# Start-up rework: idle transposes to warm the TensorEngine, first x block loaded from the ScalarEngine queue, reordered first weight splits

A Trainium2 kernel in raw Bass, reviewed for correctness before it was run.

## The reference

~~~python
import jax, jax.numpy as jnp
from jax import lax
import numpy as np
D_MODEL = 2048
BATCH = 1
SEQ = 256
DEPTH = 2
HEAD_DIM = 64
A_Q_HEADS = D_MODEL // (2 * HEAD_DIM)
A_KV_HEADS = 2
A_WINDOW = 128
B_HEADS = D_MODEL // (2 * HEAD_DIM)
C_HEADS = D_MODEL // HEAD_DIM
C_PAIRS = ((128, 1), (512, 4), (2048, 16))
BLOCK = 128
D_FF = ((8 * D_MODEL // 3 + 255) // 256) * 256
N_EVEN = (DEPTH + 1) // 2
N_ODD = DEPTH // 2
EVEN_IN = (A_Q_HEADS + 2 * A_KV_HEADS + 3 * B_HEADS) * HEAD_DIM
EVEN_OUT = (A_Q_HEADS + B_HEADS) * HEAD_DIM
ODD_IN = 3 * C_HEADS * HEAD_DIM
ODD_OUT = C_HEADS * HEAD_DIM
RMS_EPS = 1e-6
kernel_name = 'hybrid_swa_sink_stickbreak_dilated'
def rmsnorm(x, gain):
    xf = x.astype(jnp.float32)
    y = xf * lax.rsqrt(jnp.mean(xf * xf, axis=-1, keepdims=True) + RMS_EPS)
    return (y * gain.astype(jnp.float32)).astype(x.dtype)
def alibi_slopes(n):
    return jnp.exp2(-8.0 * jnp.arange(1, n + 1, dtype=jnp.float32) / n)
def band_blocks(t):
    b, g, l, h, dh = t.shape
    nb = l // BLOCK
    tp = jnp.pad(t, ((0, 0), (0, 0), (BLOCK, 0), (0, 0), (0, 0)))
    prev = tp[:, :, :l].reshape(b, g, nb, BLOCK, h, dh)
    cur = t.reshape(b, g, nb, BLOCK, h, dh)
    return jnp.concatenate([prev, cur], axis=3)
def band_geometry(nb):
    i = jnp.arange(BLOCK)[:, None]
    j = jnp.arange(2 * BLOCK)[None, :]
    dist = i + BLOCK - j
    key_pos = jnp.arange(nb)[:, None] * BLOCK - BLOCK + jnp.arange(2 * BLOCK)[None, :]
    return dist, key_pos >= 0
def swa_sink_attention(q, k, v, sinks, slopes):
    b, s, hq, dh = q.shape
    hkv = k.shape[2]
    grp = hq // hkv
    nb = s // BLOCK
    qb = q.reshape(b, nb, BLOCK, hkv, grp, dh)
    kb = band_blocks(k[:, None])[:, 0]
    vb = band_blocks(v[:, None])[:, 0]
    sc = jnp.einsum('bnqhgd,bnkhd->bnhgqk', qb, kb).astype(jnp.float32) * dh ** -0.5
    dist, kvalid = band_geometry(nb)
    valid = (dist >= 0) & (dist < A_WINDOW) & kvalid[:, None, :]
    sc = sc - slopes.reshape(hkv, grp, 1, 1) * dist.astype(jnp.float32)
    sc = jnp.where(valid[:, None, None], sc, -jnp.inf)
    sink = sinks.astype(jnp.float32).reshape(hkv, grp)[..., None]
    m = jnp.maximum(sc.max(-1), sink)
    p = jnp.exp(sc - m[..., None])
    den = p.sum(-1) + jnp.exp(sink - m)
    o = jnp.einsum('bnhgqk,bnkhd->bnqhgd', p, vb) / jnp.moveaxis(den, -1, 2)[..., None]
    return o.reshape(b, s, hq * dh).astype(q.dtype)
def stick_breaking_attention(q, k, v):
    b, s, h, dh = q.shape
    nb = s // BLOCK
    qt = q.transpose(0, 2, 1, 3)
    kt = k.transpose(0, 2, 1, 3)
    vt = v.transpose(0, 2, 1, 3)
    key_pos = jnp.arange(s)
    def one_block(n):
        qb = lax.dynamic_slice_in_dim(qt, n * BLOCK, BLOCK, axis=2)
        z = jnp.einsum('bhqd,bhkd->bhqk', qb, kt).astype(jnp.float32) * dh ** -0.5
        q_pos = n * BLOCK + jnp.arange(BLOCK)
        causal = key_pos[None, :] < q_pos[:, None]
        log_keep = jnp.where(causal, jax.nn.log_sigmoid(-z), 0.0)
        between = lax.cumsum(log_keep, axis=3, reverse=True) - log_keep
        w = jnp.where(causal, jnp.exp(jax.nn.log_sigmoid(z) + between), 0.0)
        return jnp.einsum('bhqk,bhkd->bhqd', w, vt)
    o = lax.map(one_block, jnp.arange(nb))
    return o.transpose(1, 0, 3, 2, 4).reshape(b, s, h * dh).astype(q.dtype)
def dilated_branch(q, k, v, slopes, window, dilation):
    b, s, h, dh = q.shape
    l = s // dilation
    lp = -(-l // BLOCK) * BLOCK
    nb = lp // BLOCK
    def by_residue(t):
        t = t.reshape(b, l, dilation, h, dh).transpose(0, 2, 1, 3, 4)
        return jnp.pad(t, ((0, 0), (0, 0), (0, lp - l), (0, 0), (0, 0)))
    qb = by_residue(q).reshape(b, dilation, nb, BLOCK, h, dh)
    kb = band_blocks(by_residue(k))
    vb = band_blocks(by_residue(v))
    sc = jnp.einsum('bgnqhd,bgnkhd->bgnhqk', qb, kb).astype(jnp.float32) * dh ** -0.5
    dist, kvalid = band_geometry(nb)
    valid = (dist >= 0) & (dist <= window // dilation) & kvalid[:, None, :]
    sc = sc - slopes[:, None, None] * (dist * dilation).astype(jnp.float32)
    sc = jnp.where(valid[:, None], sc, -jnp.inf)
    m = sc.max(-1)
    p = jnp.exp(sc - m[..., None])
    den = p.sum(-1)
    num = jnp.einsum('bgnhqk,bgnkhd->bgnqhd', p, vb)
    def back(t):
        t = t.reshape((b, dilation, lp) + t.shape[4:])[:, :, :l]
        t = jnp.moveaxis(t, 1, 2)
        return t.reshape((b, s) + t.shape[3:])
    return back(num), back(jnp.moveaxis(m, -1, 3)), back(jnp.moveaxis(den, -1, 3))
def dilated_mixture(q, k, v, slopes):
    b, s, h, dh = q.shape
    branches = [dilated_branch(q, k, v, slopes, w, d) for (w, d) in C_PAIRS]
    m_all = jnp.stack([br[1] for br in branches])
    wts = jnp.exp(m_all - m_all.max(0))
    num = wts[0][..., None] * branches[0][0]
    den = wts[0] * branches[0][2]
    for idx in range(1, len(branches)):
        num = num + wts[idx][..., None] * branches[idx][0]
        den = den + wts[idx] * branches[idx][2]
    out = num / den[..., None]
    return out.reshape(b, s, h * dh).astype(q.dtype)
def swiglu(h, w_gate, w_up, w_down):
    return (jax.nn.silu(h @ w_gate) * (h @ w_up)) @ w_down
def setup_inputs(seed: int = 0) -> dict:
    key = jax.random.key(seed)
    ks = jax.random.split(key, 15)
    def normal(k, shape, scale):
        return jax.random.normal(k, shape, jnp.float32) * scale
    out_scale = (2.0 * DEPTH) ** -0.5
    return {
        'x': normal(ks[0], (BATCH, SEQ, D_MODEL), 1.0),
        'attn_norm': 1.0 + normal(ks[1], (DEPTH, D_MODEL), 0.1),
        'ffn_norm': 1.0 + normal(ks[2], (DEPTH, D_MODEL), 0.1),
        'even_w_in': normal(ks[3], (N_EVEN, D_MODEL, EVEN_IN), D_MODEL ** -0.5),
        'even_q_norm': 1.0 + normal(ks[4], (N_EVEN, HEAD_DIM), 0.1),
        'even_k_norm': 1.0 + normal(ks[5], (N_EVEN, HEAD_DIM), 0.1),
        'even_sinks': normal(ks[6], (N_EVEN, A_Q_HEADS), 0.5),
        'even_w_out': normal(ks[7], (N_EVEN, EVEN_OUT, D_MODEL), EVEN_OUT ** -0.5 * out_scale),
        'odd_w_in': normal(ks[8], (N_ODD, D_MODEL, ODD_IN), D_MODEL ** -0.5),
        'odd_q_norm': 1.0 + normal(ks[9], (N_ODD, HEAD_DIM), 0.1),
        'odd_k_norm': 1.0 + normal(ks[10], (N_ODD, HEAD_DIM), 0.1),
        'odd_w_out': normal(ks[11], (N_ODD, ODD_OUT, D_MODEL), ODD_OUT ** -0.5 * out_scale),
        'ffn_w_gate': normal(ks[12], (DEPTH, D_MODEL, D_FF), D_MODEL ** -0.5),
        'ffn_w_up': normal(ks[13], (DEPTH, D_MODEL, D_FF), D_MODEL ** -0.5),
        'ffn_w_down': normal(ks[14], (DEPTH, D_FF, D_MODEL), D_FF ** -0.5 * out_scale),
    }
def reference(x, attn_norm, ffn_norm, even_w_in, even_q_norm, even_k_norm, even_sinks,
              even_w_out, odd_w_in, odd_q_norm, odd_k_norm, odd_w_out,
              ffn_w_gate, ffn_w_up, ffn_w_down):
    b, s, _ = x.shape
    slopes_a = alibi_slopes(A_Q_HEADS)
    slopes_c = alibi_slopes(C_HEADS)
    split_even = (A_Q_HEADS * HEAD_DIM,
                  (A_Q_HEADS + A_KV_HEADS) * HEAD_DIM,
                  (A_Q_HEADS + 2 * A_KV_HEADS) * HEAD_DIM,
                  (A_Q_HEADS + 2 * A_KV_HEADS + B_HEADS) * HEAD_DIM,
                  (A_Q_HEADS + 2 * A_KV_HEADS + 2 * B_HEADS) * HEAD_DIM)
    for i in range(DEPTH):
        j = i // 2
        h = rmsnorm(x, attn_norm[i])
        if i % 2 == 0:
            proj = h @ even_w_in[j]
            qa, ka, va, qb, kb, vb = jnp.split(proj, split_even, axis=-1)
            qa = rmsnorm(qa.reshape(b, s, A_Q_HEADS, HEAD_DIM), even_q_norm[j])
            ka = rmsnorm(ka.reshape(b, s, A_KV_HEADS, HEAD_DIM), even_k_norm[j])
            va = va.reshape(b, s, A_KV_HEADS, HEAD_DIM)
            oa = swa_sink_attention(qa, ka, va, even_sinks[j], slopes_a)
            ob = stick_breaking_attention(qb.reshape(b, s, B_HEADS, HEAD_DIM),
                                          kb.reshape(b, s, B_HEADS, HEAD_DIM),
                                          vb.reshape(b, s, B_HEADS, HEAD_DIM))
            mixed = jnp.concatenate([oa, ob], axis=-1) @ even_w_out[j]
        else:
            proj = h @ odd_w_in[j]
            qc, kc, vc = jnp.split(proj, 3, axis=-1)
            qc = rmsnorm(qc.reshape(b, s, C_HEADS, HEAD_DIM), odd_q_norm[j])
            kc = rmsnorm(kc.reshape(b, s, C_HEADS, HEAD_DIM), odd_k_norm[j])
            vc = vc.reshape(b, s, C_HEADS, HEAD_DIM)
            mixed = dilated_mixture(qc, kc, vc, slopes_c) @ odd_w_out[j]
        x = x + mixed
        h = rmsnorm(x, ffn_norm[i])
        x = x + swiglu(h, ffn_w_gate[i], ffn_w_up[i], ffn_w_down[i])
    return x
_drawn_inputs = setup_inputs
def setup_inputs(seed=0):
    import zlib
    import numpy as np
    out = dict(_drawn_inputs(seed))
    spreads = {}
    factors = {'even_q_norm': 6.21,
     'even_k_norm': 5.646,
     'even_sinks': 23.683,
     'odd_q_norm': 4.162,
     'odd_k_norm': 4.096}
    for name, (base, spread) in spreads.items():
        noise = np.random.default_rng([zlib.crc32(name.encode()), seed]).standard_normal(out[name].shape)
        drawn = base * np.exp(spread * noise) if base else spread * noise
        out[name] = __import__('jax').numpy.asarray(drawn.astype(out[name].dtype))
    for name, factor in factors.items():
        out[name] = (out[name] * factor).astype(out[name].dtype)
    return out
~~~

## The kernel before

This version passed the check below.

Parts that the change does not touch are left out, as marked.

~~~python
from contextlib import ExitStack, contextmanager
import numpy as np
import concourse.bass as bass
from concourse import mybir
F32 = mybir.dt.float32
F32R = mybir.dt.float32r
U16 = mybir.dt.uint16
ALU = mybir.AluOpType
ACT = mybir.ActivationFunctionType
AX_X = mybir.AxisListType.X
P = 128
HD = 64
GROUP = 8
NB = 512
CHUNK = 4 * NB
HALF = CHUNK // 2
RAW = 4
SPLIT = 4
AHEAD = 3
EPS = 1e-6
NEG = -1e30
PLAIN_Q, PLAIN_K = -1, -2
S384 = 3 * P
PAIRS = GROUP // 2
FOUR = (0, 1, 2, 3)
GROUPS_A = ((4, 7, 11, 14, 17, 21, 24, 27, 31, 34, 37), (0, 1, 2, 3, 4, 5, 6, 7), 3, 7)
FIRST_B = ((39, 42, 45, 48, 51, 54), FOUR, 2, 0)
SLOTS24 = ((1, 5, 9, 13, 17, 21), FOUR, 2, 6)
TURN_A = (7, 9, 11, 12, 14, 16, 17, 19)
TURN24 = (5, 7, 9, 11)
class Count:
    def __init__(self):
        self.c, self.per, self.i = 0, 0, None
    def past(self, n):
# ... lines 35 to 44 left out
class Counts:
    def __init__(self):
        self.half = Count()
        self.chunk = Count()
        self.x = Count()
        self.xT = Count()
        self.rms = Count()
        self.norm = Count()
        self.qkT = Count()
        self.pair = Count()
        self.hT = Count()
        self.kt = Count()
        self.sets = [Count(), Count()]
    @contextmanager
    def loop(self, eng, rounds, sets=(0, 0), **per):
        known = {"half": self.half, "chunk": self.chunk, "norm": self.norm, "qkT": self.qkT, "pair": self.pair,
                 "hT": self.hT, "kt": self.kt}
        every = [(v, per.get(k, 0)) for k, v in known.items()] + list(zip(self.sets, sets))
        start = [v.c for v, _ in every]
        with eng.Fori(0, rounds) as i:
            for v, k in every:
                v.i, v.per = (i, k) if k else (None, 0)
# ... lines 67 to 111 left out
def decoder_kernel(nc, widths, x_in, attn_norm, ffn_norm, even_w_in, even_q_norm, even_k_norm, even_sinks,
                   even_w_out, odd_w_in, odd_q_norm, odd_k_norm, odd_w_out, w_gate, w_up, w_down,
                   consts, bias_in, out):
    _, SEQ, D = x_in.shape
    FF = w_gate.shape[2]
    MT = SEQ // P
    KT = D // P
    JB = D // NB
    FB = FF // NB
    FK = FF // P
    NA = even_sinks.shape[1]
    NC = D // HD
    CG = NC // GROUP
    assert MT == 2 and KT == 16 and JB == 4 and NA == 2 * GROUP and FF % NB == 0
    AQ, AK = NA * HD, 2 * HD
# ... lines 127 to 130 left out
    BIG = ("b_keep", "b_mask", "tri", "ones")
    CONSTS = len(widths) - 1 - len(BIG) + 8 + 1
    HALVES = 4 + 8 * 8 + 2 * 4 * 8 + 3 * CG * 8 + 2 * (2 * FB * 8 + FK * 2)
    BQ = AQ + 2 * AK
    with ExitStack() as ctx:
        def sb(name, shape, dt, stack=ctx):
            return stack.enter_context(nc.sbuf_tensor(name, shape, dt))
        def sem(name):
            return ctx.enter_context(nc.semaphore(name))
# ... lines 140 to 155 left out
        oT_lo = sb("oT_lo", [P, KT, SEQ], F32R)
        q_nat = sb("q_nat", [P, MT, NB], F32)
        k_nat = sb("k_nat", [P, MT, NB], F32)
        v_nat = sb("v_nat", [P, MT, NB], F32)
# ... lines 160 to 174 left out
        msq = sb("msq", [P, MT], F32)
        rstd = sb("rstd", [P, MT], F32)
        hsum = sb("hsum", [P, MT * GROUP], F32)
        hrstd = sb("hrstd", [P, MT * GROUP], F32)
        smax = sb("smax", [P, 2, 2], F32)
        nmax = sb("nmax", [P, 2, 2], F32)
        den = sb("den", [P, 2, 2], F32)
        sink_e = sb("sink_e", [P, 2, 2], F32)
        rden = sb("rden", [P, 2, 2], F32)
        acc = [ctx.enter_context(nc.psum_tensor(f"acc{i}", [P, NB], F32)) for i in range(4)]
        work_all = ctx.enter_context(nc.psum_tensor("work", [P, 4, NB], F32))
        work = [work_all[:, i, :] for i in range(4)]
        down_bank = [work[0:2], acc[0:2], work[2:4], acc[2:4]]
        raw_loaded = [sem(f"raw_loaded{i}") for i in range(RAW)]
        first_loaded = sem("first_loaded")
        const_loaded = sem("const_loaded")
        big_loaded = sem("big_loaded")
        x_loaded = [sem(f"x_loaded{j}") for j in range(JB)]
        gain_loaded = sem("gain_loaded")
        bias_loaded = [sem(f"bias_loaded{i}") for i in range(2)]
        hi_ready = sem("hi_ready")
        lo_ready = sem("lo_ready")
        half_used = sem("half_used")
        acc_free = [sem(f"acc_free{i}") for i in range(2)]
        gainT_done = sem("gainT_done")
        gains_ready = sem("gains_ready")
        x_ready = sem("x_ready")
        xT_done = sem("xT_done")
        xhi_ready = sem("xhi_ready")
        xT_ready = sem("xT_ready")
        sumsq_ready = sem("sumsq_ready")
# ... lines 206 to 241 left out
        result_ready = sem("result_ready")
        stored = sem("stored")
        def xT_banks(j, pair):
            return (work[0:2], work[2:4], acc[0:2])[j % 2 if pair is None else pair]
        def heads_view(t):
            return t.rearrange("p m (h d) -> p (m h) d", d=HD)
        k_dup = k_nat[:, 0, :].rearrange("p (m n) -> p m n", m=MT)
        def score_banks(j, kind):
            b0 = 0 if kind == "soft" else 2 * (j % 2)
            return work_all[:, b0:b0 + 2, 0:S384]
        def out_banks(j, kind):
            b0 = 2 if kind == "soft" else 2 * (j % 2)
            return work_all[:, b0:b0 + 2, S384:NB]
        def both(t):
            return t.unsqueeze(1).broadcast_to([P, 2, S384])
        def taken_out(eng, n):
            for free, taken in zip(acc_free, n.sets):
                if taken.past(1):
                    eng.wait_ge(free, taken.value())
        def walk(eng, e):
            n = Counts()
            e.n = n
            norm_a = e.norm_a
            def half(**what):
                e.half(**what)
                n.half.c += 1
            def evacuate(dst, acc_set):
                e.evacuate(dst, acc_set)
                n.sets[acc_set].c += 1
            def xT(gain, j, needs=None, pair=None):
                e.xT(gain, j, needs, pair)
                n.xT.c += 1
            def norm_b(t):
                e.norm_b(t)
                n.norm.c += 1
            def qkT(src, dst, gain):
                e.qkT(src, dst, gain)
                n.qkT.c += 1
            def attend(slots, k, kind, kt0, layer_c=None, kv=None):
                for what, j, gone in steps_at(slots, k, kind):
                    e.attend(what, j, gone, kind, kt0, layer_c, kv)
                if k == slots[0][-1] + 1:
                    n.pair.c += sum(v is not None for v in slots[1])
            def block(acc_set, src=(xT_hi, xT_lo), extra=None, first=False, added=None):
                x0 = n.xT.c // JB * JB if n.xT.c % JB else n.xT.c - JB
                for k in range(8):
                    half(src=src, kts=(2 * k, 2 * k + 1), acc_set=acc_set, start=k == 0, stop=k == 7,
# ... lines 289 to 303 left out
            def out_projection(gain, kind, layer_c):
# ... lines 305 to 308 left out
                for j in range(JB):
                    for cc in range(last):
                        half(src=src, kts=(2 * cc, 2 * cc + 1), acc_set=j % 2, start=cc == 0, stop=cc == last - 1,
                             needs=(oT_ready, p0 + 2 * cc + 2))
                        if k == 0 and kind == "stick":
                            qkT(q_nat, qT, PLAIN_Q)
                            qkT(k_nat, kT, PLAIN_K)
                        attend(SLOTS24, k, kind, 3 * 4, layer_c)
                        k += 1
                    e.partial(acc[2 * (j % 2):2 * (j % 2) + 2], j)
                    n.sets[j % 2].c += 1
                x0 = n.x.c
                for j in range(JB):
# ... lines 322 to 325 left out
                    if j >= 1:
                        xT(gain, j - 1, x0 + j)
            def feed_forward(layer):
                x0 = n.x.c
                def with_gate(k):
                    if k == 1:
                        xT(2 + layer, 3, x0)
                    rms(k - 2)
                block(0, extra=with_gate, first=True, added=x0 - 1)
# ... lines 335 to 347 left out
                def ff_block(j, extra=None):
                    block(0, extra=lambda k: hidden(j, k))
                    e.gate(0)
                    n.sets[0].c += 1
# ... lines 352 to 354 left out
                def stage(kt, slot):
                    e.stage(kt, slot)
                    n.kt.c += 1
                with n.loop(eng, FB - 2, half=16, sets=(1, 1), hT=1) as j:
                    ff_block(j)
                ff_block(FB - 2, lambda k: stage(0, 0) if k == 5 else None)
                def rows(at, tiles=4, start=False):
                    for t in range(tiles):
# ... lines 363 to 369 left out
                rows(0, start=True)
                with n.loop(eng, FK // 4 - 2, half=8, kt=4) as j:
                    rows(j * 4 + 4)
                rows(FK - 4, tiles=2)
# ... lines 374 to 376 left out
                half(down=0, stage=3, stop=True)
                down_residual(0)
                down_residual(1)
                half(down=1, stage=2)
                if layer == 0:
                    xT(1, 0, x0 + 2, pair=2)
                half(down=1, stage=3, stop=True)
                down_residual(2)
                if layer == 0:
                    xT(1, 1, x0 + 2, pair=0)
                else:
                    down_residual(3)
            e.begin()
            xT(0, 0)
            e.first_split(0)
            xT(0, 1)
            for k in range(1, AHEAD):
                e.first_split(k)
            def with_a_queries(k):
                if k in (1, 3):
                    xT(0, 2 + k // 2)
                rms(k - 3)
            block(1, extra=with_a_queries, first=True)
            evacuate(q_nat, 1)
            for k in range(4):
                half(src=(xT_hi, xT_lo), kts=range(4 * k, 4 * k + 4), acc_set=0, start=k == 0, stop=k == 3,
                     width=2 * P)
                if k == 2:
                    norm_a(q_nat)
            e.evacuate_kv(0)
            n.sets[0].c += 1
            def layer0(t):
                if t == 0:
                    norm_b(q_nat)
                if t == 1:
                    norm_a(k_dup)
                if t == 2:
                    norm_b(k_dup)
                if t == 3:
                    qkT(k_dup, kT, 1)
                    qkT(q_nat, qT, 0)
                attend(GROUPS_A, t, "soft", 0, 0, 0)
                if t == 10:
                    norm_a(q_nat)
                if t == 13:
                    norm_b(q_nat)
                if t == 15:
                    qkT(q_nat, qT, 0)
                if t == 17:
                    evacuate(q_nat, 0)
                if t == 38:
                    qkT(q_nat, qT, PLAIN_Q)
                    qkT(k_nat, kT, PLAIN_K)
                    evacuate(v_nat, 0)
                attend(FIRST_B, t, "stick", 8)
            block(1, extra=layer0)
            evacuate(q_nat, 1)
            block(0, extra=lambda k: layer0(8 + k))
            block(1, extra=lambda k: layer0(16 + k))
            evacuate(k_nat, 1)
            block(0, extra=lambda k: layer0(24 + k))
            block(1, extra=lambda k: layer0(32 + k))
            evacuate(q_nat, 1)
            block(0, extra=lambda k: layer0(40 + k))
            evacuate(k_nat, 0)
            block(1, extra=lambda k: layer0(48 + k))
            evacuate(v_nat, 1)
            out_projection(2, "stick", None)
            feed_forward(0)
            x0 = n.x.c
            def with_queries(k):
                if k == 0:
                    down_residual(3, 1)
                if k == 1:
                    xT(1, 2, x0, pair=1)
                if k == 3:
                    xT(1, 3, x0 + 1, pair=0)
                rms(k - 2)
            block(0, extra=with_queries, first=True)
            evacuate(q_nat, 0)
            block(1, extra=lambda k: norm_a(q_nat) if k == 1 else norm_b(q_nat) if k == 3 else None)
            evacuate(k_nat, 1)
            block(0, extra=lambda k: norm_a(k_nat) if k == 1 else norm_b(k_nat) if k == 3 else None)
            evacuate(v_nat, 0)
            qkT(q_nat, qT, 2)
            qkT(k_nat, kT, 3)
            def group(g, b):
                slope0 = g * GROUP + NA
                def at(t):
                    attend(SLOTS24, t, "soft", g * 4, slope0)
                    if t in (12, 19):
                        norm_a(q_nat if t == 12 else k_nat)
                    if t in (16, 22):
                        norm_b(q_nat if t == 16 else k_nat)
                    if t == 21:
                        qkT(q_nat, qT, 2)
                block(b, extra=at)
                evacuate(q_nat, b)
                block(1 - b, extra=lambda k: at(8 + k))
                evacuate(k_nat, 1 - b)
                block(b, extra=lambda k: at(16 + k))
                evacuate(v_nat, b)
                qkT(k_nat, kT, 3)
            for g in range(CG - 1):
                group(g, (g + 1) % 2)
            out_projection(3, "soft", NA + (CG - 1) * GROUP)
            feed_forward(1)
        def nothing(*args, **named):
            return None
        class Steps:
            def __init__(self, begin=nothing, first_split=nothing, half=nothing, evacuate=nothing,
                         evacuate_kv=nothing, xT=nothing, norm_a=nothing, norm_b=nothing, qkT=nothing,
                         attend=nothing, partial=nothing, residual=nothing, down_residual=nothing,
                         squares=nothing, rms=nothing, gate=nothing, up=nothing, hidden_words=nothing,
                         hidden_turn=nothing, hidden=nothing, stage=nothing):
                self.n, self.begin, self.first_split = None, begin, first_split
                self.half, self.evacuate, self.evacuate_kv, self.xT = half, evacuate, evacuate_kv, xT
                self.norm_a, self.norm_b, self.qkT, self.attend = norm_a, norm_b, qkT, attend
                self.partial, self.residual, self.down_residual = partial, residual, down_residual
                self.squares, self.rms = squares, rms
                self.gate, self.up, self.hidden, self.stage = gate, up, hidden, stage
                self.hidden_words, self.hidden_turn = hidden_words, hidden_turn
        block = ctx.enter_context(nc.Block())
        @block.sync
        def _(sp):
            n = Counts()
            def chunk(src, tiles=None):
                if n.chunk.past(RAW):
                    sp.wait_ge(lo_ready, n.chunk.value(1 - RAW, unit=2))
                s = n.chunk.slot(RAW)
                dst = raw[:, s, :]
                if tiles:
                    dst = dst.rearrange("p (t n) -> p t n", t=tiles)
                sp.dma_start(dst, src).then_inc(raw_loaded[s], 16)
                n.chunk.c += 1
            def columns(w, cols, which=range(KT // 4), turn=()):
# ... lines 513 to 518 left out
            def turn_weights():
                turned.c += 1
                b = (turned.c - 1) % 2
                sp.wait_ge(p_split, turned.c)
                if turned.c > 2:
                    sp.wait_ge(pt_merged, 2 * (turned.c - 2))
                sp.dma_start_transpose(p_wordsT[:, b, :, :, :].rearrange("p w h (k q) -> p (w h k) q", q=P),
                                       p_words[:, b, :, :, :].rearrange("p w h k -> p (w h k)")
                                       ).then_inc(p_turned[b], 16)
                if turned.c + 2 <= bias_in.shape[0]:
                    load_bias(turned.c + 1)
            def load_bias(s):
                if s >= 2:
                    sp.wait_ge(max_made, s - 1)
                sp.dma_start(bias[:, s % 2, :, :], bias_in[s]).then_inc(bias_loaded[s % 2], 16)
            def within(turns, first):
                return [t - first for t in turns if first <= t < first + 4]
# ... lines 536 to 538 left out
                        first = 3 * j if len(which) == 3 else 12 + j
                        columns(w, slice(j * NB, (j + 1) * NB), which,
                                [k for i, k in enumerate(which) if first + i in turns])
            def feed_forward(layer):
                with n.loop(sp, FB, chunk=8) as j:
                    columns(w_gate[layer], bass.ds(j * NB, NB))
                    columns(w_up[layer], bass.ds(j * NB, NB))
                with n.loop(sp, FK // 4 - 1, chunk=4) as j:
                    for t in range(4):
                        chunk(w_down[layer][bass.ds(j * (4 * P) + t * P, P), :])
                for t in (FK - 4, FK - 3):
                    chunk(w_down[layer][t * P:(t + 1) * P, :])
                rest = w_down[layer][(FK - 2) * P:, :].rearrange("(t p) n -> p t n", p=P)
                for b in range(2):
                    chunk(rest[:, :, b * HALF:(b + 1) * HALF], 2)
            def load_x(j):
                sp.dma_start(x[:, :, j * NB:(j + 1) * NB],
                             x_in[0].rearrange("(m p) n -> p m n", p=P)[:, :, j * NB:(j + 1) * NB]
                             ).then_inc(x_loaded[j], 16)
            sp.dma_start(ident[:, :], consts[:, OFF["ident"]:OFF["ident"] + P]).then_inc(gain_loaded, 16)
            load_x(0)
            first = even_w_in[0].rearrange("(c t p) n -> c p t n", t=2, p=P)
            for h, loaded in enumerate((first_loaded, raw_loaded[0])):
                sp.dma_start(raw[:, 0, h * HALF:(h + 1) * HALF].rearrange("p (t n) -> p t n", t=2),
                             first[h][:, :, 0:NB]).then_inc(loaded, 16)
                if h == 0:
                    load_x(1)
            n.chunk.c += 1
            for k in range(1, KT // 4):
                columns(even_w_in[0], slice(0, NB), [k])
                if k < 3:
                    load_x(k + 1)
            kv = even_w_in[0].rearrange("(c t p) n -> c p t n", t=8, p=P)
            for k in range(2):
                chunk(kv[k][:, :, AQ:AQ + 2 * AK], 8)
            load_bias(0)
            load_bias(1)
            for name in BIG:
                sp.dma_start(c[name][:, :], consts[:, OFF[name]:OFF[name] + widths[name]]).then_inc(big_loaded, 16)
            for i, first in enumerate([NB] + [BQ + t * AQ + g * NB for g in range(2) for t in range(3)]):
                columns(even_w_in[0], slice(first, first + NB), turn=within(TURN_A, 4 * i))
            out_projection(even_w_out[0])
            feed_forward(0)
            for g in range(CG):
                turns = [t for t in TURN24 if t < 12 and g >= 1] + [t - 12 for t in TURN24 if t >= 12 and g >= 2]
                for t in range(3):
                    columns(odd_w_in[0], slice(g * NB + t * D, (g + 1) * NB + t * D), turn=within(turns, 4 * t))
            out_projection(odd_w_out[0], [t - 12 for t in TURN24 if t >= 12] + list(TURN24))
            feed_forward(1)
            for j in range(JB):
                for m in range(MT):
                    sp.wait_ge(result_ready, j * MT + m + 1)
                    sp.dma_start(out[0, m * P:(m + 1) * P, j * NB:(j + 1) * NB],
                                 x[:, m, j * NB:(j + 1) * NB]).then_inc(stored, 16)
            sp.wait_ge(stored, 16 * JB * MT)
        @block.gpsimd
        def _(pool):
            def begin():
                for name in widths:
                    if name not in BIG and name != "ident":
# ... lines 599 to 609 left out
            def norm_b(t):
                pool.wait_ge(hsum_ready, e.n.norm.value(1))
                w = GROUP if t is k_dup else MT * GROUP
                pool.tensor_tensor(hrstd[:, 0:w], hsum[:, 0:w], c["half"][:, 0:w], ALU.pow).then_inc(hrstd_ready, 1)
            e = Steps(begin=begin, rms=rms, norm_b=norm_b)
            walk(pool, e)
        @block.scalar
        def _(act):
            def split(more):
                n = e.n
                if n.half.i is None and n.half.c + more >= HALVES:
                    return
                s, r = n.half.slot(SPLIT, more), n.half.slot(2 * RAW, more)
                if n.half.i is None and n.half.c + more == 0:
                    act.wait_ge(first_loaded, 16)
                else:
                    act.wait_ge(raw_loaded[r // 2], n.half.turn(2 * RAW, more, plus=1, unit=16))
                if n.half.i is not None or n.half.c + more >= SPLIT:
                    act.wait_ge(half_used, n.half.value(more + 1 - SPLIT))
                act.activation(w_hi[:, s, :], raw[:, r // 2, (r % 2) * HALF:(r % 2 + 1) * HALF],
                               ACT.Copy).then_inc(hi_ready, 1)
            def begin():
                for r, g in ((0, attn_norm), (2 * KT, ffn_norm)):
                    act.dma_start(s_buf[r:r + 2 * KT, 0, 0:P],
                                  g.rearrange("l (t p) -> (l t) p", p=P)).then_inc(gain_loaded, 16)
                act.preload_act_table_set("natural_log_exp_and_others")
                act.wait_ge(gainT_done, 1)
                act.activation(gains[:, :], work[3][:, 0:4 * KT], ACT.Copy).then_inc(gains_ready, 1)
                act.wait_ge(gains_ready, 1)
            def evacuate(dst, acc_set):
                n = e.n
                act.wait_ge(half_used, n.half.value())
                act.wait_ge(rstd_ready, n.rms.value())
                if dst is v_nat:
                    act.wait_ge(o_done, n.pair.value())
                elif n.qkT.past(1):
                    act.wait_ge(qkT_done, n.qkT.value())
                for m in range(MT):
                    last = act.activation(dst[:, m, :], acc[2 * acc_set + m][:, :], ACT.Copy, scale=rstd[:, m:m + 1])
                last.then_inc(acc_free[acc_set], 1)
            def evacuate_kv(acc_set):
                act.wait_ge(half_used, e.n.half.value())
                act.wait_ge(rstd_ready, 1)
# ... lines 653 to 661 left out
            def xT_high(gain, j, needs, pair):
                act.wait_ge(xT_done, e.n.xT.value(1))
                for t in range(4):
                    kt = 4 * j + t
# ... lines 666 to 669 left out
            def squares(j):
                n = e.n
                if n.rms.c == 0:
                    act.wait_ge(x_loaded[j], 16)
                else:
                    act.wait_ge(x_ready, n.x.c - JB + j + 1)
# ... lines 676 to 681 left out
                last.then_inc(sumsq_ready, 1)
            def qkT(src, dst, gain):
                act.wait_ge(qkT_done, e.n.qkT.value(1))
                if e.n.qkT.c == 0 and e.n.qkT.i is None:
                    act.wait_ge(qgain_made, 1)
                banks = work[2:4] if dst is kT else work[0:2]
                if src is k_dup:
                    banks = banks[0:1]
# ... lines 690 to 693 left out
                last.then_inc(qkT_ready, 1)
            def attend(what, j, gone, kind, kt0, slope, kv):
                n = e.n
                pair = n.pair.value(j + 1)
# ... lines 698 to 754 left out
            def stage(kt, t):
# ... lines 756 to 759 left out
                act.activation(stage_hi[:, t, :], hT[:, bass.ds(kt, 1), :].rearrange("p a b -> p (a b)"),
                               ACT.Copy).then_inc(shi_ready, 1)
            e = Steps(begin=begin, first_split=split, half=lambda **w: split(AHEAD), evacuate=evacuate,
                      evacuate_kv=evacuate_kv, xT=xT_high, squares=squares, qkT=qkT, attend=attend,
                      gate=gate, hidden_turn=hidden_turn, stage=stage)
            walk(act, e)
        @block.vector
        def _(dve):
            def split(more):
                n = e.n
                if n.half.i is None and n.half.c + more >= HALVES:
                    return
                s, r = n.half.slot(SPLIT, more), n.half.slot(2 * RAW, more)
                dve.wait_ge(hi_ready, n.half.value(more + 1))
                dve.tensor_tensor(w_lo[:, s, :], raw[:, r // 2, (r % 2) * HALF:(r % 2 + 1) * HALF],
                                  w_hi[:, s, :].bitcast(F32), ALU.subtract).then_inc(lo_ready, 1)
            def first_split(k):
                if k < AHEAD - 1:
                    split(k)
            def evacuate_kv(acc_set):
                dve.wait_ge(const_loaded, 16 * CONSTS)
                for col in (0, 2):
                    last = dve.tensor_scalar(qk_gain[:, col:col + 1], qk_gain[:, col:col + 1], HD ** -0.5, None,
                                             ALU.mult)
                last.then_inc(qgain_made, 1)
            def xT_low(gain, j, needs, pair):
                dve.wait_ge(xhi_ready, e.n.xT.value(1))
                for t in range(4):
                    kt = 4 * j + t
                    last = dve.scalar_tensor_tensor(
                        out=xT_lo[:, kt, :], in0=xT_banks(j, pair)[t // 2][:, (t % 2) * SEQ:(t % 2 + 1) * SEQ],
                        scalar=gains[:, gain * KT + kt:gain * KT + kt + 1], in1=xT_hi[:, kt, :].bitcast(F32),
# ... lines 792 to 810 left out
            def norm_b(t):
# ... lines 812 to 814 left out
                dve.tensor_tensor(v, v, hrstd[:, 0:w].unsqueeze(2).broadcast_to([P, w, HD]),
                                  ALU.mult).then_inc(normed, 1)
            def attend(what, j, gone, kind, kt0, slope, kv):
                n = e.n
                pair = n.pair.value(j + 1)
# ... lines 820 to 832 left out
                if (what, kind) == ("qk", "soft"):
# ... lines 834 to 838 left out
                    for b in range(2):
                        for m, (lo, hi) in enumerate(((0, P), (P, S384))):
                            last = dve.tensor_tensor_reduce(s_buf[:, b, lo:hi], work[b][:, lo:hi],
                                                            bias[:, at, b, lo:hi], 1.0, -3e38, ALU.add, ALU.max,
                                                            smax[:, b, m:m + 1])
# ... lines 844 to 936 left out
                for w in range(2):
                    last = dve.tensor_copy(words[:, w, :, :].rearrange("p m n -> p (m n)"), pairs[:, :, w])
                last.then_inc(words_ready, 1)
            def hidden(j):
                n = e.n
                dve.wait_ge(wordsT_loaded, n.hT.value(1, unit=4 * 16))
                pairs = hT[:, bass.ds(j * 4, 4), :].rearrange("p a q -> p (a q)").bitcast(U16)
                for w in range(2):
                    last = dve.tensor_copy(pairs.rearrange("p (n w) -> p n w", w=2)[:, :, w],
                                           wordsT[:, w, :, :].rearrange("p a q -> p (a q)"))
                last.then_inc(hT_ready, 1)
            def stage(kt, t):
                dve.wait_ge(shi_ready, e.n.kt.value(1))
                dve.tensor_tensor(stage_lo[:, t, :], hT[:, bass.ds(kt, 1), :].rearrange("p a b -> p (a b)"),
                                  stage_hi[:, t, :].bitcast(F32), ALU.subtract).then_inc(slo_ready, 1)
            e = Steps(first_split=first_split, half=lambda **w: split(AHEAD - 1), evacuate_kv=evacuate_kv, xT=xT_low,
                      rms=rms, norm_a=norm_a, norm_b=norm_b, attend=attend, partial=partial,
                      residual=residual, down_residual=down_residual, up=up, hidden_words=hidden_words,
                      hidden=hidden, stage=stage)
            walk(dve, e)
        @block.tensor
        def _(pe):
            scored = Count()
            def begin():
                pe.wait_ge(gain_loaded, 16 * 3)
                pe.transpose(work[3][:, 0:4 * KT], s_buf[0:4 * KT, 0, 0:P],
                             ident[0:4 * KT, 0:4 * KT]).then_inc(gainT_done, 1)
            def three(out_ps, x_hi, x_lo, wh, wl, start, stop):
                pe.matmul(out_ps, x_hi, wh, start=start, stop=False)
                pe.matmul(out_ps, x_hi, wl, start=False, stop=False)
                return pe.matmul(out_ps, x_lo, wh, start=False, stop=stop)
            def half(src=None, kts=None, acc_set=None, start=False, stop=False, width=NB, needs=None,
                     added=None, down=None, stage=None, staged_since=0):
                n = e.n
                s = n.half.slot(SPLIT)
                pe.wait_ge(lo_ready, n.half.value(1))
                if down is None:
                    if start and n.sets[acc_set].past(1):
                        pe.wait_ge(acc_free[acc_set], n.sets[acc_set].value())
                    if start and added is not None:
# ... lines 977 to 999 left out
            def four_by_two(src, banks, tiles=4):
# ... lines 1001 to 1004 left out
                return last
            def xT(gain, j, needs, pair):
                n = e.n
                if needs is None:
                    pe.wait_ge(x_loaded[j], 16)
                else:
                    pe.wait_ge(x_ready, needs)
                if n.xT.c >= 2:
                    pe.wait_ge(xT_ready, n.xT.c - 1)
                if n.xT.c == 1:
                    pe.wait_ge(gains_ready, 1)
                four_by_two(lambda m, t: x[:, m, (4 * j + t) * P:(4 * j + t + 1) * P],
                            xT_banks(j, pair)).then_inc(xT_done, 1)
            def qkT(src, dst, gain):
                n = e.n
                if gain < 0:
# ... lines 1021 to 1025 left out
                if dst is qT and scored.c:
                    pe.wait_ge(max_made, scored.c)
                banks = work[2:4] if dst is kT else work[0:2]
                four_by_two(lambda m, t: src[:, m, t * P:(t + 1) * P], banks,
                            2 if src is k_dup else 4).then_inc(qkT_done, 1)
            def attend(what, j, gone, kind, kt0, slope, kv):
                n = e.n
                pair = n.pair.value(j + 1)
# ... lines 1034 to 1058 left out
                if what == "qk" and j % PAIRS == 0:
                    pe.wait_ge(qkT_ready, n.qkT.value())
                    taken_out(pe, n)
                if (what, kind) == ("qk", "soft"):
# ... lines 1063 to 1066 left out
                    key = j if kv is None else j // 4
                    for m, (lo, hi) in ((1, (P, S384)), (0, (0, P))):
                        for b in range(2):
                            last = pe.matmul(work[b][:, lo:hi], qT[rows[b], j % 4, m * P:(m + 1) * P],
                                             kT[rows[b], key, 0:hi - lo], start=True, stop=True)
                    last.then_inc(s_done, 1)
                if (what, kind) == ("qk", "stick"):
                    banks = score_banks(j, kind)
                    for b in range(2):
                        pe.matmul(banks[:, b, 0:SEQ], kT[rows[b], j, 0:P], qT[rows[b], j, :], start=True, stop=False,
                                  skip_group_check=True)
                    for b in range(2):
                        last = pe.matmul(banks[:, b, SEQ:S384], kT[rows[b], j, P:SEQ], qT[rows[b], j, P:SEQ],
                                         start=False, stop=False, skip_group_check=True)
                    last.then_inc(s_done, 1)
            e = Steps(begin=begin, half=half, xT=xT, qkT=qkT, attend=attend)
            walk(pe, e)
_INS = ['x', 'attn_norm', 'ffn_norm', 'even_w_in', 'even_q_norm', 'even_k_norm', 'even_sinks', 'even_w_out',
        'odd_w_in', 'odd_q_norm', 'odd_k_norm', 'odd_w_out', 'ffn_w_gate', 'ffn_w_up', 'ffn_w_down']
def kernel(**inputs):
    import numpy as _np
    import concourse.bacc as _bacc
    from concourse import mybir as _mybir
    from concourse.bass_utils import run_bass_kernel_spmd as _run
    nc = _bacc.Bacc("TRN2", target_bir_lowering=False, num_devices=1)
    consts, widths, bias = make_constants(inputs['even_sinks'].shape[1], inputs['x'].shape[2] // HD)
    arrays, args = {}, []
    for name, a in [(name, inputs[name]) for name in _INS] + [('consts', consts), ('bias', bias)]:
        a = _np.ascontiguousarray(a)
        arrays[f"in_{name}_dram"] = a
        args.append(nc.dram_tensor(f"in_{name}_dram", a.shape, _mybir.dt.from_np(a.dtype), kind="ExternalInput").ap())
    args.append(nc.dram_tensor("out_0_dram", inputs['x'].shape, _mybir.dt.float32, kind="ExternalOutput").ap())
# ... lines 1099 to 1102 left out
~~~

## The change

The change shortens the kernel's first microseconds. While the first DMAs are in flight, the TensorEngine runs transposes on a zeroed piece of `q_nat`, so that its clock gate opens before real work arrives, and shorter bursts fill the gaps around the first two x transposes. The first block of x is now issued from the ScalarEngine's queue, so it no longer shares SyncEngine issue time with the first weight chunk. The second weight split moves ahead of the second x transpose, because its data should land earlier.

~~~diff
--- before.py
+++ after.py
@@ -186,8 +186,9 @@
         work = [work_all[:, i, :] for i in range(4)]
         down_bank = [work[0:2], acc[0:2], work[2:4], acc[2:4]]
         raw_loaded = [sem(f"raw_loaded{i}") for i in range(RAW)]
         first_loaded = sem("first_loaded")
+        zeros_made = sem("zeros_made")
         const_loaded = sem("const_loaded")
         big_loaded = sem("big_loaded")
         x_loaded = [sem(f"x_loaded{j}") for j in range(JB)]
         gain_loaded = sem("gain_loaded")
@@ -253,8 +254,12 @@
             b0 = 2 if kind == "soft" else 2 * (j % 2)
             return work_all[:, b0:b0 + 2, S384:NB]
         def both(t):
             return t.unsqueeze(1).broadcast_to([P, 2, S384])
+        def load_x(eng, j):
+            eng.dma_start(x[:, :, j * NB:(j + 1) * NB],
+                          x_in[0].rearrange("(m p) n -> p m n", p=P)[:, :, j * NB:(j + 1) * NB]
+                          ).then_inc(x_loaded[j], 16)
         def taken_out(eng, n):
             for free, taken in zip(acc_free, n.sets):
                 if taken.past(1):
                     eng.wait_ge(free, taken.value())
@@ -388,11 +393,13 @@
                     down_residual(3)
             e.begin()
             xT(0, 0)
             e.first_split(0)
+            e.first_split(1)
+            e.turn_idle(6)
             xT(0, 1)
-            for k in range(1, AHEAD):
-                e.first_split(k)
+            e.turn_idle(4)
+            e.first_split(2)
             def with_a_queries(k):
                 if k in (1, 3):
                     xT(0, 2 + k // 2)
                 rms(k - 3)
@@ -483,14 +490,14 @@
             feed_forward(1)
         def nothing(*args, **named):
             return None
         class Steps:
-            def __init__(self, begin=nothing, first_split=nothing, half=nothing, evacuate=nothing,
+            def __init__(self, begin=nothing, turn_idle=nothing, first_split=nothing, half=nothing, evacuate=nothing,
                          evacuate_kv=nothing, xT=nothing, norm_a=nothing, norm_b=nothing, qkT=nothing,
                          attend=nothing, partial=nothing, residual=nothing, down_residual=nothing,
                          squares=nothing, rms=nothing, gate=nothing, up=nothing, hidden_words=nothing,
                          hidden_turn=nothing, hidden=nothing, stage=nothing):
-                self.n, self.begin, self.first_split = None, begin, first_split
+                self.n, self.begin, self.turn_idle, self.first_split = None, begin, turn_idle, first_split
                 self.half, self.evacuate, self.evacuate_kv, self.xT = half, evacuate, evacuate_kv, xT
                 self.norm_a, self.norm_b, self.qkT, self.attend = norm_a, norm_b, qkT, attend
                 self.partial, self.residual, self.down_residual = partial, residual, down_residual
                 self.squares, self.rms = squares, rms
@@ -550,25 +557,19 @@
                     chunk(w_down[layer][t * P:(t + 1) * P, :])
                 rest = w_down[layer][(FK - 2) * P:, :].rearrange("(t p) n -> p t n", p=P)
                 for b in range(2):
                     chunk(rest[:, :, b * HALF:(b + 1) * HALF], 2)
-            def load_x(j):
-                sp.dma_start(x[:, :, j * NB:(j + 1) * NB],
-                             x_in[0].rearrange("(m p) n -> p m n", p=P)[:, :, j * NB:(j + 1) * NB]
-                             ).then_inc(x_loaded[j], 16)
             sp.dma_start(ident[:, :], consts[:, OFF["ident"]:OFF["ident"] + P]).then_inc(gain_loaded, 16)
-            load_x(0)
             first = even_w_in[0].rearrange("(c t p) n -> c p t n", t=2, p=P)
             for h, loaded in enumerate((first_loaded, raw_loaded[0])):
                 sp.dma_start(raw[:, 0, h * HALF:(h + 1) * HALF].rearrange("p (t n) -> p t n", t=2),
                              first[h][:, :, 0:NB]).then_inc(loaded, 16)
-                if h == 0:
-                    load_x(1)
             n.chunk.c += 1
+            load_x(sp, 1)
             for k in range(1, KT // 4):
                 columns(even_w_in[0], slice(0, NB), [k])
                 if k < 3:
-                    load_x(k + 1)
+                    load_x(sp, k + 1)
             kv = even_w_in[0].rearrange("(c t p) n -> c p t n", t=8, p=P)
             for k in range(2):
                 chunk(kv[k][:, :, AQ:AQ + 2 * AK], 8)
             load_bias(0)
@@ -628,8 +629,9 @@
                     act.wait_ge(half_used, n.half.value(more + 1 - SPLIT))
                 act.activation(w_hi[:, s, :], raw[:, r // 2, (r % 2) * HALF:(r % 2 + 1) * HALF],
                                ACT.Copy).then_inc(hi_ready, 1)
             def begin():
+                load_x(act, 0)
                 for r, g in ((0, attn_norm), (2 * KT, ffn_norm)):
                     act.dma_start(s_buf[r:r + 2 * KT, 0, 0:P],
                                   g.rearrange("l (t p) -> (l t) p", p=P)).then_inc(gain_loaded, 16)
                 act.preload_act_table_set("natural_log_exp_and_others")
@@ -772,8 +774,10 @@
                 s, r = n.half.slot(SPLIT, more), n.half.slot(2 * RAW, more)
                 dve.wait_ge(hi_ready, n.half.value(more + 1))
                 dve.tensor_tensor(w_lo[:, s, :], raw[:, r // 2, (r % 2) * HALF:(r % 2 + 1) * HALF],
                                   w_hi[:, s, :].bitcast(F32), ALU.subtract).then_inc(lo_ready, 1)
+            def begin():
+                dve.memset(q_nat[:, 0, 0:2 * P], 0.0).then_inc(zeros_made, 1)
             def first_split(k):
                 if k < AHEAD - 1:
                     split(k)
             def evacuate_kv(acc_set):
@@ -948,17 +952,22 @@
             def stage(kt, t):
                 dve.wait_ge(shi_ready, e.n.kt.value(1))
                 dve.tensor_tensor(stage_lo[:, t, :], hT[:, bass.ds(kt, 1), :].rearrange("p a b -> p (a b)"),
                                   stage_hi[:, t, :].bitcast(F32), ALU.subtract).then_inc(slo_ready, 1)
-            e = Steps(first_split=first_split, half=lambda **w: split(AHEAD - 1), evacuate_kv=evacuate_kv, xT=xT_low,
+            e = Steps(begin=begin, first_split=first_split, half=lambda **w: split(AHEAD - 1), evacuate_kv=evacuate_kv, xT=xT_low,
                       rms=rms, norm_a=norm_a, norm_b=norm_b, attend=attend, partial=partial,
                       residual=residual, down_residual=down_residual, up=up, hidden_words=hidden_words,
                       hidden=hidden, stage=stage)
             walk(dve, e)
         @block.tensor
         def _(pe):
             scored = Count()
+            def turn_idle(times):
+                for _ in range(times):
+                    pe.transpose(work[2][:, 0:P], q_nat[:, 0, 0:P], q_nat[:, 0, P:2 * P])
             def begin():
+                pe.wait_ge(zeros_made, 1)
+                turn_idle(16)
                 pe.wait_ge(gain_loaded, 16 * 3)
                 pe.transpose(work[3][:, 0:4 * KT], s_buf[0:4 * KT, 0, 0:P],
                              ident[0:4 * KT, 0:4 * KT]).then_inc(gainT_done, 1)
             def three(out_ps, x_hi, x_lo, wh, wl, start, stop):
@@ -1078,9 +1087,9 @@
                     for b in range(2):
                         last = pe.matmul(banks[:, b, SEQ:S384], kT[rows[b], j, P:SEQ], qT[rows[b], j, P:SEQ],
                                          start=False, stop=False, skip_group_check=True)
                     last.then_inc(s_done, 1)
-            e = Steps(begin=begin, half=half, xT=xT, qkT=qkT, attend=attend)
+            e = Steps(begin=begin, turn_idle=turn_idle, half=half, xT=xT, qkT=qkT, attend=attend)
             walk(pe, e)
 _INS = ['x', 'attn_norm', 'ffn_norm', 'even_w_in', 'even_q_norm', 'even_k_norm', 'even_sinks', 'even_w_out',
         'odd_w_in', 'odd_q_norm', 'odd_k_norm', 'odd_w_out', 'ffn_w_gate', 'ffn_w_up', 'ffn_w_down']
 def kernel(**inputs):
~~~

## The check

The check is the build for the chip, then a run in the instruction-level simulator with its race detector on. The run must end, and the outputs must be finite and agree with the reference within bounds. The ways it can end:

A. it passes
B. a data race: two accesses to the same memory (SBUF, PSUM or DRAM) that nothing orders, a PSUM bank conflict among them
C. a semaphore race: a wait that different increments can meet, or an increment or clear that is not ordered with a wait and can change what the wait sees
D. deadlock or hang: instructions wait on each other for ever, whether the build finds the cycle, the simulator stops, or the run times out
E. NaN or inf turns up in an output or on the way
F. wrong values: finite, but they differ from the reference by more than the check allows
G. a read of memory that was never written or still holds another tile's data, or an access out of bounds
H. the build refuses the kernel: no space, an operand or instruction that the hardware rules do not allow, or a check of the builder such as low-precision accumulation
I. the chip stops the program with an error

## The review, before the run

**PSUM bank of the idle transposes (highest risk).** `turn_idle` always writes `work[2][:, 0:P]`. It carries no wait and no increment. It runs at three points in TensorEngine program order.

- `turn_idle(16)` in `begin`: the only other PSUM use is the gain transpose into `work[3][:, 0:4 * KT]`, which ScalarE reads. That is another bank, and nobody reads `work[2]` yet. Safe.
- `turn_idle(6)` after `xT(0, 0)`: `xT_banks(0, None)` is `work[0:2]`, which ScalarE and VectorE are then reading. `work[2]` is still unread. Safe.
- `turn_idle(4)` after `xT(0, 1)`: `xT_banks(1, None)` picks index `1 % 2 = 1`, which is `work[2:4]`. The idle target is therefore the first bank of the result just produced.

Work out the last case. `xT(0, 1)` ends with `.then_inc(xT_done, 1)`, taking `xT_done` to 2. ScalarE's `xT_high` waits for that and then reads the banks. VectorE's `xT_low` waits on `xhi_ready` and reads `xT_banks(j, pair)[t // 2][:, (t % 2) * SEQ:(t % 2 + 1) * SEQ]`. For t = 0 that is `work[2][:, 0:256]`, which contains columns 0 to 127.

The TensorEngine's next four instructions write zeros to those same 128 columns. The wait that protects reuse, `pe.wait_ge(xT_ready, n.xT.c - 1)`, sits inside `xT` only. Its next occurrence is in `xT(0, 2)`, later in the stream.

Nothing orders the four writes against the ScalarE read or the VectorE read. This is a write-after-read race on the same bytes and the same bank in all four quadrants. The Trainium skill's PSUM page also lists TensorE writing a bank × quadrant while another engine reads it as a collision.

If the writes land first, half of K tile 4 (kt = 4, probably tokens 0 to 127) becomes zero in `xT_hi` and `xT_lo`. That would give finite wrong values. The race detector should report the unordered access before any comparison.

**`q_nat` zeros.** VectorE's memset covers `q_nat[:, 0, 0:2 * P]`, exactly the two operands the transposes read. `pe.wait_ge(zeros_made, 1)` orders the first read; later bursts follow in program order. The first visible overwrite is `evacuate(q_nat, 1)`, which waits on `half_used` from matmuls later in the TensorEngine stream. Safe. Zero times zero gives no NaN.

**`zeros_made`.** One increment and one wait for 1, outside any loop. Safe.

**x loads.** `load_x(act, 0)` and `load_x(sp, 1..3)` give each `x_loaded[j]` exactly one increment of 16. The waiters still ask for 16. The gain total stays three DMAs against `16 * 3`. Safe.

**Weight splits.** ScalarE still issues splits 0, 1, 2 in order. Split 1 uses r = 1, so it waits on `raw_loaded[0]`, incremented by the second half-load. VectorE runs splits 0 and 1 and skips 2, as before. `hi_ready` and `lo_ready` counts are unchanged, and w slots 0 to 2 are below `SPLIT`, so no reuse occurs.

**Deadlock.** Moving split 1 ahead of `xT(0, 1)` makes ScalarE and VectorE wait on a SyncEngine load that depends on no compute. `gains_ready` is raised in ScalarE's `begin`, before that. No cycle.

**Build.** The transposes are 128×128 fp32 into a 512-byte span of one bank. Shapes and dtypes match the existing transposes. The stand-in identity is all zeros, which leaves a small chance of a builder or simulator objection.

**Least trust:** `e.turn_idle(4)` directly after `xT(0, 1)`, with its fixed target `work[2]`.

A 3%, B 88%, C 1%, D 1%, E 0.5%, F 4%, G 1%, H 1%, I 0.5%.

Forecast: B.

## The result

The version failed with a data race.

~~~text
PsumBankConflict: PSUM bank conflict (core 0): Activation READ(work) and the earlier PE WRITE(work) both use PSUM bank 6, partitions 0-31, and nothing orders them: the earlier instruction is PE instruction #43 and engine Activation is only synchronized with PE instructions through #39. Two engines may not access one 2048-byte PSUM bank within the same 32-partition quadrant at the same time, reads included and whether or not their bytes overlap (here partitions 0-127 on PE and 0-127 on Activation): the bank is one single-ported RAM per partition and the hardware does not arbitrate. On trn2 the NEFF runs to completion and NRT reports TRAINIUM_NC_ERROR_TYPE_PSUM_COLLISION (NRT_EXEC_COMPLETED_WITH_ERR, code 1004), a colliding read can return corrupted data and a colliding Activation or DVE write is mostly dropped; measured for every pairing of a PE write, an Activation read or write and a DVE read or write in one block, clean across quadrants and across banks. Order the two with a semaphore wait, or put them on different banks. (neuron-cc's scheduler fences such pairs, in a pass concourse does not run; Tile serializes the accesses to each PSUM bank.)
Prior Instruction I-5002 :  PE Matmult out=[dt.float32@work_set+1024:[[2048, 128], [1, 128]]] in=[dt.float32@q_nat_set+128:[[1024, 128], [1, 128]], dt.float32@q_nat_set:[[1024, 128], [1, 128]]] start_tensor_calc=True stop_tensor_calc=True is_transpose=True tile_size=(128, 128) tile_position=(0, 0) 
Current Instruction I-746 : ACT Activation wait:S[xT_done]>=2 out=[dt.float32r@xT_hi_set+1024:[[4096, 128], [1, 256]]] in=[dt.float32@work_set+1024:[[2048, 128], [1, 256]], 0, dt.float32@gains_set+4:[[64, 128], [1, 1]], 0] func=ActivationFunctionType.Copy 
~~~

## The repair

A later version passed the same check. Against the failing version:

~~~diff
--- before.py
+++ after.py
@@ -389,21 +389,21 @@
                 down_residual(2)
                 if layer == 0:
                     xT(1, 1, x0 + 2, pair=0)
                 else:
                     down_residual(3)
             e.begin()
             xT(0, 0)
             e.first_split(0)
             e.first_split(1)
-            e.turn_idle(6)
+            e.keep_busy(8)
             xT(0, 1)
-            e.turn_idle(4)
+            e.keep_busy(1)
             e.first_split(2)
             def with_a_queries(k):
                 if k in (1, 3):
                     xT(0, 2 + k // 2)
                 rms(k - 3)
             block(1, extra=with_a_queries, first=True)
             evacuate(q_nat, 1)
             for k in range(4):
                 half(src=(xT_hi, xT_lo), kts=range(4 * k, 4 * k + 4), acc_set=0, start=k == 0, stop=k == 3,
@@ -485,24 +485,24 @@
                 evacuate(v_nat, b)
                 qkT(k_nat, kT, 3)
             for g in range(CG - 1):
                 group(g, (g + 1) % 2)
             out_projection(3, "soft", NA + (CG - 1) * GROUP)
             feed_forward(1)
         def nothing(*args, **named):
             return None
         class Steps:
-            def __init__(self, begin=nothing, turn_idle=nothing, first_split=nothing, half=nothing, evacuate=nothing,
+            def __init__(self, begin=nothing, keep_busy=nothing, first_split=nothing, half=nothing, evacuate=nothing,
                          evacuate_kv=nothing, xT=nothing, norm_a=nothing, norm_b=nothing, qkT=nothing,
                          attend=nothing, partial=nothing, residual=nothing, down_residual=nothing,
                          squares=nothing, rms=nothing, gate=nothing, up=nothing, hidden_words=nothing,
                          hidden_turn=nothing, hidden=nothing, stage=nothing):
-                self.n, self.begin, self.turn_idle, self.first_split = None, begin, turn_idle, first_split
+                self.n, self.begin, self.keep_busy, self.first_split = None, begin, keep_busy, first_split
                 self.half, self.evacuate, self.evacuate_kv, self.xT = half, evacuate, evacuate_kv, xT
                 self.norm_a, self.norm_b, self.qkT, self.attend = norm_a, norm_b, qkT, attend
                 self.partial, self.residual, self.down_residual = partial, residual, down_residual
                 self.squares, self.rms = squares, rms
                 self.gate, self.up, self.hidden, self.stage = gate, up, hidden, stage
                 self.hidden_words, self.hidden_turn = hidden_words, hidden_turn
         block = ctx.enter_context(nc.Block())
         @block.sync
         def _(sp):
@@ -955,24 +955,24 @@
                                   stage_hi[:, t, :].bitcast(F32), ALU.subtract).then_inc(slo_ready, 1)
             e = Steps(begin=begin, first_split=first_split, half=lambda **w: split(AHEAD - 1), evacuate_kv=evacuate_kv, xT=xT_low,
                       rms=rms, norm_a=norm_a, norm_b=norm_b, attend=attend, partial=partial,
                       residual=residual, down_residual=down_residual, up=up, hidden_words=hidden_words,
                       hidden=hidden, stage=stage)
             walk(dve, e)
         @block.tensor
         def _(pe):
             scored = Count()
-            def turn_idle(times):
+            def keep_busy(times):
                 for _ in range(times):
-                    pe.transpose(work[2][:, 0:P], q_nat[:, 0, 0:P], q_nat[:, 0, P:2 * P])
+                    pe.matmul(acc[0][:, 0:P], q_nat[:, 0, 0:P], q_nat[:, 0, P:2 * P], start=True, stop=True)
             def begin():
                 pe.wait_ge(zeros_made, 1)
-                turn_idle(16)
+                keep_busy(11)
                 pe.wait_ge(gain_loaded, 16 * 3)
                 pe.transpose(work[3][:, 0:4 * KT], s_buf[0:4 * KT, 0, 0:P],
                              ident[0:4 * KT, 0:4 * KT]).then_inc(gainT_done, 1)
             def three(out_ps, x_hi, x_lo, wh, wl, start, stop):
                 pe.matmul(out_ps, x_hi, wh, start=start, stop=False)
                 pe.matmul(out_ps, x_hi, wl, start=False, stop=False)
                 return pe.matmul(out_ps, x_lo, wh, start=False, stop=stop)
             def half(src=None, kts=None, acc_set=None, start=False, stop=False, width=NB, needs=None,
                      added=None, down=None, stage=None, staged_since=0):
@@ -1082,19 +1082,19 @@
                 if (what, kind) == ("qk", "stick"):
                     banks = score_banks(j, kind)
                     for b in range(2):
                         pe.matmul(banks[:, b, 0:SEQ], kT[rows[b], j, 0:P], qT[rows[b], j, :], start=True, stop=False,
                                   skip_group_check=True)
                     for b in range(2):
                         last = pe.matmul(banks[:, b, SEQ:S384], kT[rows[b], j, P:SEQ], qT[rows[b], j, P:SEQ],
                                          start=False, stop=False, skip_group_check=True)
                     last.then_inc(s_done, 1)
-            e = Steps(begin=begin, turn_idle=turn_idle, half=half, xT=xT, qkT=qkT, attend=attend)
+            e = Steps(begin=begin, keep_busy=keep_busy, half=half, xT=xT, qkT=qkT, attend=attend)
             walk(pe, e)
 _INS = ['x', 'attn_norm', 'ffn_norm', 'even_w_in', 'even_q_norm', 'even_k_norm', 'even_sinks', 'even_w_out',
         'odd_w_in', 'odd_q_norm', 'odd_k_norm', 'odd_w_out', 'ffn_w_gate', 'ffn_w_up', 'ffn_w_down']
 def kernel(**inputs):
     import numpy as _np
     import concourse.bacc as _bacc
     from concourse import mybir as _mybir
     from concourse.bass_utils import run_bass_kernel_spmd as _run
     nc = _bacc.Bacc("TRN2", target_bir_lowering=False, num_devices=1)
~~~

## Why

The fault is the fixed target of `turn_idle` together with the place of its third call. `turn_idle` writes `work[2][:, 0:P]` and has neither a wait nor an increment. The call `e.turn_idle(4)` stands directly after `xT(0, 1)`, and `xT_banks(1, None)` picks index `1 % 2 = 1`, which is `work[2:4]`. The burst therefore writes zeros over the first bank of the transpose result that has just been handed over.

The message can be followed by count. The four `acc` tensors come before `work`, so bank 6 fits `work[2]`. Offset `work_set+1024` is two banks of 512 fp32.

TensorEngine instructions, waits not counted, run as follows:

- 16 idle transposes;
- 1 gain transpose, which makes 17;
- 8 for `xT(0, 0)`, which makes 25;
- 6 idle, which makes 31;
- 8 for `xT(0, 1)`, which makes 39;
- 4 idle, which makes 43.

The 8 is four tiles by `MT == 2`. The body of `four_by_two` is left out, but the totals meet the message exactly. ScalarE is "only synchronized with PE instructions through #39", the instruction that raises `xT_done` to 2, and the conflicting write is #43, the last of the burst.

The reader is the activation with `wait:S[xT_done]>=2`. Its output offset, `xT_hi_set+1024`, is kt = 4 at 256 columns each, and its scale is `gains_set+4`. It reads 256 columns from `work_set+1024`, and the burst writes the first 128 of them. This is a race on the same bytes, not merely a shared bank.

The semaphore covers only what precedes its increment. The wait in the other direction, `pe.wait_ge(xT_ready, n.xT.c - 1)`, lies inside `xT`, and `turn_idle` does not pass through it.

The other two bursts are harmless. During the first, nothing reads bank 6. During the second, ScalarE and VectorE read `work[0:2]`, banks 4 and 5, and ScalarE may still be reading the gains from `work[3]`, bank 7.

In the repair, the decisive part is the new destination, `acc[0][:, 0:P]`. `xT_banks` with `pair` None never picks `acc`. The block that follows accumulates in set 1, which is `acc[2]` and `acc[3]`. The next use of `acc[0]` is the key and value projection with `acc_set=0`, whose first half has `start=k == 0`. It runs later on the same engine, and readers of that set wait on `half_used`. The zeros are never read there, so this cures the race and does not merely silence the check.

The other lines do not remove it:

- The rename from `turn_idle` to `keep_busy` does nothing for ordering.
- The burst lengths 11, 8 and 1 do not either; one unordered write into `work[2]` after `xT(0, 1)` would still be unordered.
- Replacing `transpose` by `matmul` does not order anything. It may concern warming: the Trainium skill's "TensorE: Matmul & The Clock Gate" says transposes do not count as array activity in the same way.

All these edits came together, so no run isolates the destination; the code does. A smaller edit would be the old transposes aimed at `acc[0]` (not run). VectorE's `xT_low` reads the same bank and looks exposed too, since `xhi_ready` does not wait for the burst. The message does not report on it. The wrong values that could have resulted are not shown either.

## On a chip

Yes, it could do harm: the Trainium skill's "PSUM — Partial Sum Buffer" says that a TensorEngine write meeting a ScalarE or VectorE access in one bank and quadrant is not arbitrated, can return wrong data to the reader, and ends the run with status 1004. If the zeros land before the reads instead, the code shows that half of the columns for kt = 4 would be read as zeros without any collision. Which of the two would happen, if either, depends on timing that nothing here shows.

## The review in hindsight

The review was right, in both letter and cause. The deciding step was to evaluate `xT_banks(1, None)` to `work[2:4]` and set that beside the fixed `work[2][:, 0:P]`, after treating the three bursts separately. It then saw that `xT_done` is raised before the burst and that `turn_idle` waits for nothing.

One detail is true but incomplete. The review calls `pe.wait_ge(xT_ready, n.xT.c - 1)` the wait that protects reuse and says its next occurrence is in `xT(0, 2)`. At that call `n.xT.c` is 2, so it waits only for 1. By the two-ahead scheme that is the release of `work[0:2]`. Of the waits inside `xT`, the release of `work[2:4]` is the one for 2, in `xT(0, 3)`. Even placing the burst after the wait in `xT(0, 2)` would not have been safe. This does not alter the finding.

## What to carry to other kernels

When filler work is added to an engine's stream to keep it busy, its writes count like any others: work out the physical bank at every call site and list which engine may still be reading or writing it. A completion semaphore orders a reader behind at most the instructions up to its increment, so a write issued after the increment needs a wait in the other direction or a bank and quadrant that no other engine may be using and where no accumulation is open. Where banks alternate with a call index, a fixed scratch bank that is safe after one call can be live after the next. The message has the rule go by bank and quadrant, whether or not the bytes overlap, so disjoint columns would not have helped.
